# A change to a kernel

A Trainium2 kernel in Tile. Each change is traced through the code before it is run; then its result is given, and at the end why.

## The inputs

From the reference program:

~~~python
D_MODEL = 1024
BATCH = 1
SEQ = 512
DEPTH = 1
DEC_BATCH = 8
DEC_SEQ = 8
PAST_LEN = 1024
PAGE_SIZE = 128
CHUNK = 128
A_WIDTH = D_MODEL
A_GROUPS = 8
A_GDIM = A_WIDTH // A_GROUPS
N_HEADS = 16
HEAD_DIM = 64
N_KV_HEADS = 4
Q_PER_KV = N_HEADS // N_KV_HEADS
WINDOW = 128
N_BUCKETS = 32
MAX_DISTANCE = 128
D_FF = -(-8 * D_MODEL // (3 * 256)) * 256
DEEPNORM_ALPHA = (2 * DEPTH) ** 0.25
DEEPNORM_BETA = (8 * DEPTH) ** -0.25
LN_EPS = 1e-5
NEG_INF = -1e30
O_U = 0
O_V = O_U + A_WIDTH
O_Q = O_V + A_WIDTH
O_K = O_Q + N_HEADS * HEAD_DIM
O_VV = O_K + N_KV_HEADS * HEAD_DIM
O_G = O_VV + N_KV_HEADS * HEAD_DIM
IN_WIDTH = O_G + 2 * D_MODEL
kernel_name = "hybrid_gmlp_swa_sink_decoder_step"
_drawn_inputs = setup_inputs
def setup_inputs(seed: int = 0) -> dict:
    key = jax.random.key(seed)
    ks = jax.random.split(key, 24)
    f32 = jnp.float32
    nrm = lambda k, shp, sc: jax.random.normal(k, shp, f32) * sc
    return {
        "x_prompt": nrm(ks[0], (BATCH, SEQ, D_MODEL), 1.0),
        "x_sample": nrm(ks[1], (DEC_BATCH, DEC_SEQ, D_MODEL), 1.0),
        "cache_swa_k": nrm(ks[2], (DEPTH, DEC_BATCH, WINDOW, N_KV_HEADS, HEAD_DIM), 1.0),
        "cache_swa_v": nrm(ks[3], (DEPTH, DEC_BATCH, WINDOW, N_KV_HEADS, HEAD_DIM), 1.0),
        "rel_bias": nrm(ks[4], (N_BUCKETS, N_HEADS), 0.5),
        "w_in": nrm(ks[5], (DEPTH, D_MODEL, IN_WIDTH), D_MODEL ** -0.5),
        "ln_v_g": 1.0 + nrm(ks[6], (DEPTH, A_WIDTH), 0.05),
        "ln_v_b": nrm(ks[7], (DEPTH, A_WIDTH), 0.02),
        "w_s": nrm(ks[8], (DEPTH, A_GROUPS, CHUNK, CHUNK), CHUNK ** -0.5),
        "b_s": 1.0 + nrm(ks[9], (DEPTH, A_GROUPS, CHUNK), 0.1),
        "sinks": nrm(ks[10], (DEPTH, N_HEADS), 0.5),
        "w_pa": nrm(ks[11], (DEPTH, A_WIDTH, D_MODEL), A_WIDTH ** -0.5),
        "w_pb": nrm(ks[12], (DEPTH, N_HEADS * HEAD_DIM, D_MODEL), (N_HEADS * HEAD_DIM) ** -0.5),
        "w_o": nrm(ks[13], (DEPTH, D_MODEL, D_MODEL), DEEPNORM_BETA * D_MODEL ** -0.5),
        "ln1_g": 1.0 + nrm(ks[14], (DEPTH, D_MODEL), 0.05),
        "ln1_b": nrm(ks[15], (DEPTH, D_MODEL), 0.02),
        "w_gate": nrm(ks[16], (DEPTH, D_MODEL, D_FF), D_MODEL ** -0.5),
        "w_up": nrm(ks[17], (DEPTH, D_MODEL, D_FF), D_MODEL ** -0.5),
        "w_down": nrm(ks[18], (DEPTH, D_FF, D_MODEL), DEEPNORM_BETA * D_FF ** -0.5),
        "ln2_g": 1.0 + nrm(ks[19], (DEPTH, D_MODEL), 0.05),
        "ln2_b": nrm(ks[20], (DEPTH, D_MODEL), 0.02),
    }
def setup_inputs(seed=0):
    import zlib
    import numpy as np
    out = dict(_drawn_inputs(seed))
    spreads = {}
    factors = {'ln_v_b': 2.873,
     'b_s': 3.162,
     'sinks': 27.002,
     'ln1_b': 2.772,
     'ln2_b': 2.951,
     'rel_bias': 3.268}
    for name, (base, spread) in spreads.items():
        noise = np.random.default_rng([zlib.crc32(name.encode()), seed]).standard_normal(out[name].shape)
        drawn = base * np.exp(spread * noise) if base else spread * noise
        out[name] = __import__('jax').numpy.asarray(drawn.astype(out[name].dtype))
    for name, factor in factors.items():
        out[name] = (out[name] * factor).astype(out[name].dtype)
    return out
~~~

## The kernel

This version passes the check below. Parts that the changes do not touch are left out, as marked.

~~~python
import math
from contextlib import ExitStack
import numpy as np
import concourse.bacc as bacc
import concourse.bass as bass
import concourse.tile as tile
from concourse import mybir
from concourse.bass_utils import run_bass_kernel_spmd
F32 = mybir.dt.float32
F32R = mybir.dt.float32r
I32 = mybir.dt.int32
AF = mybir.ActivationFunctionType
ALU = mybir.AluOpType
AX = mybir.AxisListType
P = 128
D = 1024
KC = D // P
NP = 512
NS = 64
NT = NP + NS
HB = NT // 2
NB = NP // P
H = 16
HD = 64
G = 4
DB = 8
DS = 8
W = 128
SK = W + DS
DFF = 2816
FC = DFF // P
# ... lines 32 to 34 left out
NBKT = 32
# ... lines 36 to 38 left out
    half = NBKT // 2
# ... lines 40 to 52 left out
    col = W + np.arange(DS * SK)
# ... lines 54 to 58 left out
HALVES = ((0, 0, HB), (1, HB, NT))
EARLY = ((0, 0, 2 * P), (1, 2 * P, NT))
class Builder:
    def __init__(self, ctx, tc, I, O):
        self.tc, self.nc, self.I, self.O = tc, tc.nc, I, O
        pool = lambda name, bufs, **k: ctx.enter_context(tc.tile_pool(name=name, bufs=bufs, **k))
        self.pk = pool("pk", 1)
        self.px = pool("px", 1)
        self.pc = pool("pc", 22)
        self.pr = pool("pr", 5)
        self.ps_ = pool("psg", 4)
        self.pt = pool("pt", 2)
        self.praw = pool("praw", 3)
        self.phi = pool("phi", 4)
        self.plo = pool("plo", 4)
# ... lines 74 to 79 stand in the diff
        return self.pr.tile([P] + shape, dt, tag="r", name=name)
    def SG(self, name):
        return self.ps_.tile([P, NT], F32, tag="sg", name=name)
    def PS(self, name):
        return self.pp.tile([P, 2, 512], F32, tag="ps", name=name)
    def bank(self, name):
        return self.pb.tile([P, 512], F32, tag="b", name=name)
    def ST(self, n, name):
        return self.pst.tile([P, n], F32, tag=name, name=name)
    def split(self, hi, lo, src):
        self.nc.scalar.copy(out=hi, in_=src)
        return self.nc.vector.tensor_tensor(out=lo, in0=src, in1=hi.bitcast(F32), op=ALU.subtract)
    def fetch(self, n, parts=1):
        while len(self.raws) <= min(n, self.I["wall"].shape[0] - 1):
            i = len(self.raws)
            raw = self.praw.tile([P, 1024], F32, tag="raw", name=f"raw{i}")
            for w in range(parts):
                s = slice(w * 1024 // parts, (w + 1) * 1024 // parts)
                self.nc.sync.dma_start(out=raw[:, s], in_=self.I["wall"][i][:, s])
            self.raws.append(raw)
    def convert(self, n, parts=1, roomy=()):
        while len(self.pieces) <= min(n, self.I["wall"].shape[0] - 1):
            i = len(self.pieces)
            self.fetch(i + 2)
            if i in roomy:
                hi, lo = (self.C([1024], F32R, f"{x}{i}") for x in ("hi", "lo"))
            else:
                hi = self.phi.tile([P, 1024], F32R, tag="hi", name=f"hi{i}")
                lo = self.plo.tile([P, 1024], F32R, tag="lo", name=f"lo{i}")
            for w in range(parts):
                s = slice(w * 1024 // parts, (w + 1) * 1024 // parts)
                self.last_split = self.split(hi[:, s], lo[:, s], self.raws[i][:, s])
            self.pieces.append((hi, lo))
    def unit(self, a, parts=1, ahead=1):
        n = self.unit_no
        self.unit_no += 1
        self.convert(n + ahead, parts)
        f = lambda t: t.rearrange("p (a b) -> p a b", a=a)
        return tuple(f(t) for t in self.pieces[n])
    def weight_group(self):
# ... lines 120 to 130 stand in the diff
            k = len(ops)
            hi = self.phi.tile([P, 1024], F32R, tag="hi", name=f"ghi{n}_{k}")
            lo = self.plo.tile([P, 1024], F32R, tag="lo", name=f"glo{n}_{k}")
            self.last_split = self.split(hi[:, :w], lo[:, :w], src[:, :w])
            for i, x in enumerate(names):
                ops[x] = tuple(q(y, i).rearrange("p (c m) -> p c m", c=4) for y in (hi, lo))
        sub = lambda e, out, x, y: e.tensor_tensor(out=out, in0=x, in1=y, op=ALU.subtract)
        def sums():
# ... lines 139 to 153 stand in the diff
            xh, xl = act(c)
            on = {} if first else {"skip_group_check": True}
            self.mm(out, wh[:, c], xh, first and c == 0, False, **on)
            self.mm(out, wh[:, c], xl, False, False, **on)
            self.mm(out, wl[:, c], xh, False, last and c == 3, **on)
    def mm(self, out, l, r, start, stop, **more):
        self.last_mm = self.nc.tensor.matmul(out, l, r, start=start, stop=stop, **more)
    def fm(self, ps, u, act, blocks=HALVES, ks=range(KC)):
        wh, wl = u
        for k in ks:
            xh, xl = act(k)
            for w, xs in ((wh, (xh, xl)), (wl, (xh,))):
                for b, t0, t1 in blocks:
                    for i, x in enumerate(xs):
                        self.mm(
                            (ps[b] if isinstance(ps, list) else ps[:, b])[:, : t1 - t0], w[:, k, :], x[:, t0:t1],
                            k == 0 and w is wh and i == 0, k == KC - 1 and w is wl,
                        )
    def tm(self, out, act, wh, wl, t, first, last):
        xh, xl, xs = act
        if t < NB:
            s = slice(t * P, (t + 1) * P)
            self.mm(out, xh[:, s], wh, first, False)
            self.mm(out, xh[:, s], wl, False, False)
            self.mm(out, xl[:, s], wh, False, last)
        else:
            self.mm(out, xs, wh, first, False)
            self.mm(out, xs, wl, False, last)
# ... lines 182 to 184 left out
    def stats(self, st, z, n, half):
        if half == 0:
            st = self.pst.tile([P, 12], F32, tag="lnst", name="lnst", bufs=6)
        self.nc.vector.bn_stats(
            out=st[:n, 6 * half : 6 * half + 6], in_=z[:n, 512 * half : 512 * half + 512])
        return st
    def layer_norm(self, st, z, n, g, b):
        nc = self.nc
        mv = self.ST(2, "lnmv")
        r = self.ST(1, "lnr")
        nc.vector.bn_aggr(out=mv[:n], in_=st[:n].rearrange("p (a b) -> p a b", a=2))
        self.rstd(mv, r, n)
        nc.vector.scalar_tensor_tensor(
            out=z[:n], in0=z[:n], scalar=mv[:n, 0:1], in1=g[:n], op0=ALU.subtract, op1=ALU.mult)
        nc.vector.scalar_tensor_tensor(
            out=z[:n], in0=z[:n], scalar=r[:n], in1=b[:n], op0=ALU.mult, op1=ALU.add)
    def bcast(self, dst, src):
        self.nc.sync.dma_start(out=dst, in_=src.to_broadcast([P, src.shape[-1]]))
    def build(self):
        psum = lambda name, bufs: self.tc.tile_pool(
            name=name, bufs=bufs, space=bass.MemoryType.PSUM, reuse_waits="tile")
# ... lines 206 to 217 stand in the diff
        nc = self.nc
        self.ident = self.pk.tile([P, P], F32, name="ident")
        ones = self.SG("ones")
        nc.gpsimd.memset(ones[:, :P], 1.0)
        nc.vector.memset(ones[:, P : P + 1], 1.0)
        nc.scalar.copy(out=ones[:, P + 1 : P + 2], in_=ones[:, P : P + 1])
        nc.gpsimd.affine_select(
            out=self.ident[:], in_=ones[:, :P], pattern=[[1, P]], compare_op=ALU.is_equal,
# ... lines 226 to 231 left out
        ps = self.bank("warm")
        for _ in range(10):
            self.mm(ps, z[:, :P], z[:], True, True)
    def load_x(self):
        nc, xT = self.nc, self.I["xT"]
# ... lines 237 to 239 left out
        self.fetch(0, parts=2)
# ... lines 241 to 247 left out
    def xact(self, k):
        return self.X[:, k, :NT], self.X[:, k, NT:]
# ... lines 250 to 301 left out
        nc.scalar.copy(out=self.kraw[:, c, :], in_=ps[:, 1, HB - 192 : HB])
# ... lines 303 to 322 left out
    def values(self, between):
# ... lines 324 to 328 left out
        for t in range(NB + 1):
# ... lines 330 to 344 left out
            else:
                nc.scalar.copy(out=vout[:NS, 256:512], in_=o[NS:])
                nc.vector.tensor_tensor(
                    out=self.avS[:NS], in0=o[:NS], in1=vout[:NS, 256:512], op=ALU.add)
                self.new_rows("swa_v_sample", self.avS)
    def new_rows(self, name, rows):
        o = self.O[name]
        for b in range(DB):
            self.nc.sync.dma_start(out=o[b, W - DS :], in_=rows[DS * b : DS * b + DS])
# ... lines 354 to 365 stand in the diff
        nc = self.nc
        q0 = n * P
        sc = self.PS(f"sc{g}_{n}")
        for r in range(4):
            q = self.qs[2 * g + r // 2][:, r % 2, q0 : q0 + P]
            s = slice(q0 - P if n else 0, q0 + P if n else 2 * P)
            o = sc[:, r // 2, 256 * (r % 2) : 256 * (r % 2) + 256]
            self.mm(o, q, self.kt[g][:, 0, s], True, False)
            self.mm(o, q, self.kt[g][:, 1, s], False, True)
# ... lines 375 to 387 left out
        st = self.ST(16, "att")
        nm, rs, es, rec = (st[:, 4 * i : 4 * i + 4] for i in range(4))
        nc.vector.tensor_reduce(out=nm, in_=sel, axis=AX.X, op=ALU.max, negate=True)
        sg = self.sinks[:, 4 * g : 4 * g + 4]
# ... lines 392 to 405 left out
        po = self.bank(f"pT{g}_{n}")
# ... lines 407 to 409 left out
        pt = self.R([2, 512], F32R, f"pt{g}_{n}")
# ... lines 411 to 413 left out
        pc = self.R([2, 512], F32R, f"pc{g}_{n}")
# ... lines 415 to 423 left out
        po = self.bank(f"po{g}_{n}")
# ... lines 425 to 429 left out
        nc.scalar.copy(out=bot[:HD, :512], in_=po[HD:])
# ... lines 431 to 451 left out
    def sample_scores(self, kc):
        nc = self.nc
        S = self.C([DB, SK], F32, "samS")
# ... lines 455 to 466 left out
        st = self.ST(32, "satt")
# ... lines 468 to 474 left out
        nc.scalar.activation(out=es, in_=nm, func=AF.Exp, bias=self.sink_p[:, 0:1])
        nc.vector.tensor_tensor(out=rs, in0=rs, in1=es, op=ALU.add)
        nc.vector.reciprocal(out=rec, in_=rs)
        nc.vector.tensor_tensor(
            out=S[:], in0=S[:], in1=rec.unsqueeze(2).to_broadcast([P, DB, SK]), op=ALU.mult)
        return S
    def sample_turn(self, S):
        nc = self.nc
        f32c = lambda s, n: self.C(s, F32, n)
# ... lines 484 to 505 stand in the diff
            for b in range(DB):
                self.mm(o[:, b], vc[b // 4][:, b % 4, HD * g : HD * g + HD], pT[:, b, 32 * g : 32 * g + 32],
                        False, b == DB - 1)
        for g, o in enumerate(outs):
            for r in range(4):
                i = r % 2
                dst = self.yB[g][HD * i : HD * i + HD, r // 2, NP:].rearrange("p (b t) -> p b t", b=DB)
                src = o.rearrange("p b (r t) -> p b r t", r=4)[:, :, r]
# ... lines 514 to 517 left out
    def projections_and_attention(self):
        nc = self.nc
        self.X = self.px.tile([P, KC, 2 * NT], F32R, tag="x", name="X")
        self.XS = self.C([KC, P], F32R, "XS")
        misc = self.misc = self.C([1152], F32, "misc")
        self.kraw = misc[:, :384].rearrange("p (c t) -> p c t", c=2)
        self.Z = self.C([G, 4, 32], F32, "Z")
        self.kt, self.qs, self.u, self.T = [], {}, [], []
# ... lines 526 to 529 left out
        tiles = [self.PS(f"ps0_{c}") for c in range(2)]
# ... lines 531 to 553 left out
        self.yB = []
# ... lines 555 to 560 left out
        for i, (g, n) in enumerate(blocks):
# ... lines 562 to 573 left out
            waiting = g, n, turned
# ... lines 575 to 582 left out
        S, vc = self.sample
        turned = self.sample_turn(S)
        self.sample_rest = lambda: self.sample_values(vc, *turned)
    def run(self, gen):
        for _ in gen:
            pass
    def column_tile(self, kind, c):
        ps = self.PS(f"ps{kind}{c}")
        u = self.unit(KC)
        self.fm(ps, u, self.xact, ks=range(7))
        yield
        self.fm(ps, u, self.xact, ks=range(7, KC))
# ... lines 595 to 604 left out
    def small_tables(self):
        nc, misc = self.nc, self.misc
        self.cmask = misc[:, 384:512].bitcast(I32)
        one = self.SG("one")
# ... lines 609 to 617 left out
        self.bcast(self.sinks, self.I["sinks"])
        nc.sync.dma_start(out=self.sink_p[:, 0:1], in_=self.I["sinks_p"])
        nc.gpsimd.tensor_scalar_mul(self.nsinks, self.sinks, -1.0)
        nc.gpsimd.tensor_scalar_mul(self.sink_p[:, 1:2], self.sink_p[:, 0:1], -1.0)
        m = one[:, 256:264]
        nc.gpsimd.affine_select(
            out=m, in_=one[:, :DB], pattern=[[-DS, DB]], compare_op=ALU.is_ge, fill=0.0, base=0,
            channel_multiplier=1)
# ... lines 626 to 637 stand in the diff
        lnb = self.C([D], F32, "lnvb")
        self.bcast(lng[:], self.I["ln_v_g"])
        self.bcast(lnb[:], self.I["ln_v_b"])
        ws = self.C([8, P], F32, "ws")
        nc.sync.dma_start(out=ws[:], in_=self.I["wsT"])
        nc.gpsimd.affine_select(
            out=ws[:], in_=ws[:], pattern=[[0, 8], [1, P]], compare_op=ALU.is_ge, fill=0.0, base=0,
# ... lines 645 to 651 stand in the diff
                out=wd[DS * b : DS * b + DS, :, DS * b : DS * b + DS], in_=self.I["wsT"][:DS, :, :DS])
        nc.gpsimd.affine_select(
            out=wd[:NS], in_=wd[:NS], pattern=[[0, 8], [1, NS]], compare_op=ALU.is_ge, fill=0.0, base=0,
# ... lines 655 to 753 stand in the diff
        nc.scalar.copy(out=t[:, :NT], in_=src[:])
        nc.vector.tensor_tensor(
            out=t[:, NT + NS :], in0=src[:, :NP], in1=t[:, :NP].bitcast(F32), op=ALU.subtract)
        nc.vector.tensor_tensor(
            out=t[:, NT : NT + NS], in0=src[:, NP:], in1=t[:, NP:NT].bitcast(F32), op=ALU.subtract)
        return t
    def tmact(self, t):
        return t[:, :NP], t[:, NT + NS :], t[:, NP : NP + 2 * NS]
    def residual(self, t, z, acc, s):
        nc = self.nc
        if t < NB:
            return nc.vector.scalar_tensor_tensor(
                out=z[:, s], in0=z[:, s], scalar=ALPHA, in1=acc, op0=ALU.mult, op1=ALU.add)
        else:
            low = self.SG("low")
            nc.scalar.copy(out=low[:NS, :512], in_=acc[NS:])
            nc.vector.scalar_tensor_tensor(
                out=z[:NS, s], in0=z[:NS, s], scalar=ALPHA, in1=low[:NS, :512], op0=ALU.mult, op1=ALU.add)
            return nc.vector.tensor_tensor(out=z[:NS, s], in0=z[:NS, s], in1=acc[:NS], op=ALU.add)
    def output_projection(self):
        nc = self.nc
        lng = self.C([D], F32, "ln1g")
        lnb = self.C([D], F32, "ln1b")
# ... lines 777 to 782 left out
        self.x1T = self.px.tile([P, KC, 2 * NT], F32R, tag="x", name="x1T")
        self.x1raw = [[self.C([4 * HB], F32, f"x1raw{a}{c}") for c in range(2)] for a in range(2)]
        acc = self.accumulators("o0")
        for n in range(4):
            wh, wl = self.unit(2, ahead=int(n < 3))
            for t in range(NB + 1):
                for i in range(2):
                    k = 2 * n + i
                    self.tm(acc[t], self.tmact(self.m[k]), wh[:, i], wl[:, i], t, k == 0, k == KC - 1)
        st = [None] * (NB + 1)
        rows = [P] * NB + [NS]
        for t in range(NB + 1):
            self.residual(t, z[t], acc[t], slice(0, 512))
            st[t] = self.stats(None, z[t], rows[t], 0)
        n = self.unit_no
        self.convert(n + 6, roomy=range(n, n + 4))
        us = [self.unit(2) for _ in range(4)]
# ... lines 800 to 807 stand in the diff
            for c in range(2):
                src = pt[c][:, : 4 * n].rearrange("p (k t) -> p k t", k=4)
                for a in range(2):
                    t0, t1 = max(t * P, a * HB), min(t * P + n, a * HB + HB)
                    if t0 < t1:
                        nc.scalar.copy(
                            out=self.x1raw[a][c].rearrange("p (k t) -> p k t", k=4)[:, :, t0 - a * HB : t1 - a * HB],
                            in_=src[:, :, t0 - t * P : t1 - t * P])
                hi = self.x1T[:, 4 * c : 4 * c + 4, t * P : t * P + n]
                lo = self.x1T[:, 4 * c : 4 * c + 4, NT + t * P : NT + t * P + n]
# ... lines 818 to 828 stand in the diff
                    self.layer_norm(st[n], z[n], rows[n], lng, lnb)
            if i in (2, 3):
                turn(order[i - 2])
        self.turn = turn
        self.x1 = z
    def ffn(self):
        nc = self.nc
        x1T = self.x1T
        act = lambda k: (x1T[:, k, :NT], x1T[:, k, NT:])
        self.h = []
        self.hraw = [self.C([2, NT], F32, "hraw0")]
        us = [self.unit(KC, ahead=0) for _ in range(4)]
        ps = [[self.bank(f"ffn0_{i}_{b}") for b in range(2)] for i in range(4)]
        spare = [p[1] for p in ps]
        turns = [(2, (spare[0], spare[3])), (NB, (spare[1][:, :256], spare[1][:, 256:])),
                 (3, (spare[0], spare[2]))]
        for i in range(4):
            self.fm(ps[i], us[i], act, blocks=EARLY[:1])
            if i < 3:
                self.turn(*turns[i])
        for i in range(4):
            self.fm(ps[i], us[i], act, blocks=EARLY[1:])
            if i % 2:
                sg = self.SG(f"silu{i // 2}")
                for b, t0, t1 in EARLY:
                    s = slice(t0, t1)
# ... lines 855 to 875 stand in the diff
        tt = lambda e, out, x, y, op: e.tensor_tensor(out=out, in0=x, in1=y, op=op)
        tt(nc.vector, a22, a21, a22, ALU.add)
        tt(nc.gpsimd, a21, a11, a21, ALU.subtract)
        tt(nc.vector, a11, a22, a11, ALU.subtract)
        tt(nc.vector, a12, a12, a11, ALU.subtract)
        out = []
        for i, src in ((0, a22), (1, a11), (3, a12), (2, a21)):
            hi, lo = (self.C([4, HB], F32R, f"S{i}{x}") for x in "hl")
            f = lambda t: t.rearrange("p c t -> p (c t)")
# ... lines 885 to 935 stand in the diff
            self.h.append(self.stacked(self.hraw[j // 2][:, j % 2], f"h{j}"))
    def ffn_down(self):
        nc = self.nc
        lng = self.px.tile([P, 2, D], F32, tag="x", name="ln2")
        self.bcast(lng[:, 0], self.I["ln2_g"])
        self.bcast(lng[:, 1], self.I["ln2_b"])
        nu = FC // 2
        banks = lambda name, n: [self.bank(f"{name}_{i}") for i in range(n)]
# ... lines 944 to 956 stand in the diff
            self.residual(t, self.x1[t], acc[t], slice(0, 512))
            st[t] = self.stats(None, self.x1[t], rows[t], 0)
        *acc, spare = banks("d1", NB + 2)
        t3 = [acc[NB - 1][:, :256], spare[:, :256]]
        last = 4
        for n in range(nu - last):
            wh, wl = self.unit(2)
# ... lines 964 to 973 left out
        us = [self.unit(2) for _ in range(last)]
        def rest(t, out, c):
            for k in range(2 * (nu - last), FC):
                wh, wl = us[k // 2 - (nu - last)]
                self.tm(out, self.tmact(self.h[k]), wh[:, k % 2, c], wl[:, k % 2, c], t,
                        False, k == FC - 1)
# ... lines 980 to 1018 left out
def _weights(w_in, w_pa, w_pb, w_o, w_gate, w_up, w_down):
    units = []
    def fm(w):
        units.append(w.reshape(KC, P, P).transpose(1, 0, 2).reshape(P, 1024))
    def pair(w1, w2):
        b = [w.reshape(2, KC // 2, P, P).transpose(0, 2, 1, 3).reshape(2, P, 512) for w in (w1, w2)]
        units.append(np.concatenate([b[0][0], b[1][0]], 1))
        units.append(np.concatenate([b[1][1], b[0][1]], 1))
    def tm(w):
        n = w.shape[1]
        a = 1024 // n
        w = w.reshape(-1, a, P, n).transpose(0, 2, 1, 3)
        units.extend(w.reshape(-1, P, 1024))
    o_v, o_q, o_k, o_av, o_g = 1024, 2048, 3072, 3328, 3584
    col = lambda o, c: w_in[:, o + P * c : o + P * c + P]
    tm(np.concatenate([col(o_k, 0), col(o_q, 0)], 1))
    fm(col(o_q, 1))
    tm(w_in[:, o_av:o_g])
    fm(col(o_q, 2))
    start = {"q": o_q, "k": o_k, "u": 0, "g": o_g}
    for kind, c in FILLS:
# ... lines 1040 to 1052 stand in the diff
        g, u = (w[:, P * j : P * j + P] for w in (w_gate, w_up))
        if j < 2:
            fm(g)
            fm(u)
        else:
            pair(g, u)
    for i in range(2):
        tm(w_down[:, 512 * i : 512 * i + 512])
# ... lines 1061 to 1095 left out
    I = {
        n: nc.dram_tensor(f"in_{n}_dram", v.shape, mybir.dt.from_np(v.dtype), kind="ExternalInput").ap()
        for n, v in arrays.items()
    }
    O = {
        n: nc.dram_tensor(f"out_{n}_dram", s, F32, kind="ExternalOutput").ap()
        for n, (s, _) in _OUTS.items()
    }
# ... lines 1104 to 1111 left out
~~~

## The check

Each version is built for the chip and then run in the instruction-level simulator with its race detector on. The run must end, and the outputs must be finite and agree with the reference within bounds. A version can fail by a data race, a semaphore race, a deadlock, NaN or inf, wrong values, a read of memory that it has not written, or a refusal by the build. The simulator fills memory that was never written with NaN and refuses most reads of bytes that still belong to an earlier tile. Tile gives a tile its slot at its first write; tiles of one tag take their slots in the order in which the code first writes them, while other ready work may be reordered; a deadlock over slots is found when the kernel is built. The race detector takes semaphore waits and drains, with what follows from them, as order. Queue order serves between TensorE's matmuls and transposes, except in the row-tile case below; on another engine it does not order a compute instruction's write after an earlier compute instruction's read, whatever the distance. It also counts as data races, when nothing orders them, two engines on one PSUM bank and 32-partition quadrant, reads included; two matmuls from different row tiles of one tiling mode into one bank and quadrant; and two Pool instructions in which different Q7 cores both read or both write the same 16 partitions, the cores being counted from each operand's start partition. A wait on an engine's compute instruction covers its earlier compute instructions. Most reads of SBUF or PSUM bytes last written under another tensor's name are refused, padding included.

## Change 1, to the kernel above

~~~diff
--- before.py
+++ after.py
@@ -74,6 +74,7 @@
         self.pst = pool("pst", 4)
         self.pd = pool("pd", 1, space=bass.MemoryType.DRAM)
         self.unit_no, self.raws, self.pieces = 0, [], []
+        self.rest, self.todo, self.spots = None, [], ()
     def C(self, shape, dt, name):
         return self.pc.tile([P] + shape, dt, tag="c", name=name)
     def R(self, shape, dt, name):
@@ -120,11 +121,11 @@
         nc = self.nc
         n = self.unit_no
         self.unit_no += 2
-        self.fetch(n + 2)
+        self.fetch(n + 1)
         q = lambda t, i: t[:, 512 * i : 512 * i + 512]
         a, b = self.raws[n], self.raws[n + 1]
         self.pieces += [None, None]
-        t = self.pt.tile([P, 1536], F32, tag="t", name=f"t{n}")
+        t = self.pt.tile([P, 1024], F32, tag="t", name=f"t{n}")
         ops = {}
         def parts(src, *names):
             w = 512 * len(names)
@@ -139,15 +140,74 @@
             sub(nc.vector, q(t, 0), q(b, 0), q(a, 1))
             sub(nc.vector, q(a, 1), q(a, 1), q(a, 0))
             sub(nc.gpsimd, q(t, 1), q(b, 0), q(a, 1))
-            sub(nc.gpsimd, q(t, 2), q(b, 1), q(t, 1))
-        return {
-            "ops": ops,
-            "sums": sums,
-            "1": lambda: (parts(a, "B11", "T1"), self.fetch(n + 3)),
-            "2": lambda: parts(t, "T3", "T2"),
-            "3": lambda: (parts(b, "B22", "B21"), self.fetch(n + 4)),
-            "4": lambda: parts(t[:, 1024:], "T4"),
+        def step1():
+            parts(a, "B11", "T1")
+            self.fetch(n + 2)
+        def step3():
+            parts(b, "B22", "B21")
+            sub(nc.gpsimd, q(b, 1), q(b, 1), q(t, 1))
+        def step4():
+            parts(b[:, 512:], "T4")
+            self.fetch(n + 5)
+        return {"ops": ops, "sums": sums, "1": step1, "2": lambda: parts(t, "T3", "T2"), "3": step3, "4": step4}
+    def units_ahead(self):
+        one = lambda: self.convert(len(self.pieces))
+        return {"sums": lambda: None, "1": one, "2": one, "3": one}
+    def first_pair(self):
+        self.w = self.weight_group()
+        for x in ("sums", "1", "2", "3"):
+            self.w[x]()
+    def spare(self, spot):
+        if spot in self.spots and self.todo:
+            self.todo.pop(0)()
+    def pair(self, name, left, g, u, first, final, more):
+        nc = self.nc
+        x, y, z = (self.bank(f"{n}{name}")[:, :HB] for n in "xyz")
+        lo, hi = slice(0, HB), slice(HB, NT)
+        w, rest = self.w, self.rest
+        nxt = self.weight_group() if more else self.units_ahead()
+        go = lambda out, n, first=True: self.product(out, w["ops"][n], left[n], first, True)
+        add = lambda t, s, ps: nc.vector.tensor_tensor(out=t[:, s], in0=ps, in1=t[:, s], op=ALU.add)
+        nxt["sums"]()
+        go(x, "B11")
+        nc.scalar.copy(out=g[:, lo], in_=x)
+        self.spare(0)
+        go(z, "T1")
+        nc.scalar.copy(out=u[:, hi], in_=z)
+        nxt["1"]()
+        if rest:
+            rest()
+        w["4"]()
+        self.spare(2)
+        go(x, "T2", False)
+        nc.scalar.copy(out=u[:, lo], in_=x)
+        self.spare(3)
+        go(z, "B22", False)
+        add(u, lo, z)
+        go(y, "B21")
+        add(g, lo, y)
+        first()
+        nxt["3"]()
+        go(x, "T3", False)
+        add(u, hi, x)
+        nxt["2"]()
+        def finish():
+            go(x, "T4", False)
+            final(x)
+        self.rest, self.w = finish, nxt
+    def end_pairs(self):
+        self.rest()
+        self.rest = None
+    @staticmethod
+    def left(x, S):
+        out = {
+            "B11": lambda c: (x[:, c, :HB], x[:, c, NT : NT + HB]),
+            "B21": lambda c: (x[:, 4 + c, :HB], x[:, 4 + c, NT : NT + HB]),
+            "T4": lambda c: (x[:, 4 + c, HB:NT], x[:, 4 + c, NT + HB :]),
         }
+        for n, (hi, lo) in zip(("T1", "T2", "T3", "B22"), S):
+            out[n] = lambda c, hi=hi, lo=lo: (hi[:, c], lo[:, c])
+        return out
     def product(self, out, w, act, first, last):
         wh, wl = w
         for c in range(4):
@@ -206,12 +266,11 @@
         with psum("pp0", 3) as self.pp, psum("pb0", 2) as self.pb:
             self.constants()
             self.projections_and_attention()
-        with psum("pp", 4) as self.pp:
+        with psum("pb", 8) as self.pb:
             self.sample_first()
             self.gmlp()
             self.merge()
             self.output_projection()
-        with psum("pb", 8) as self.pb:
             self.ffn()
             self.ffn_down()
     def constants(self):
@@ -354,12 +413,12 @@
     def key_outputs(self):
         nc = self.nc
         kout = self.SG("kout")
-        ps = self.PS("pskout")
+        ps = self.bank("pskout")
         for c in range(2):
-            nc.tensor.transpose(ps[:, 0, P * c : P * c + P], self.kraw[:, c, :P], self.ident[:])
-            nc.tensor.transpose(ps[:NS, 0, 256 + P * c : 256 + P * c + P], self.kraw[:, c, P:], self.ident[:])
-        nc.scalar.copy(out=kout[:, :256], in_=ps[:, 0, :256])
-        nc.scalar.copy(out=kout[:NS, 256:512], in_=ps[:NS, 0, 256:512])
+            nc.tensor.transpose(ps[:, P * c : P * c + P], self.kraw[:, c, :P], self.ident[:])
+            nc.tensor.transpose(ps[:NS, 256 + P * c : 256 + P * c + P], self.kraw[:, c, P:], self.ident[:])
+        nc.scalar.copy(out=kout[:, :256], in_=ps[:, :256])
+        nc.scalar.copy(out=kout[:NS, 256:512], in_=ps[:NS, 256:512])
         nc.sync.dma_start(out=self.O["swa_k_prompt"], in_=kout[:, :256])
         self.new_rows("swa_k_sample", kout[:, 256:512])
     def attention_scores(self, g, n):
@@ -484,22 +543,23 @@
         pnew = self.SG("pnew")
         nc.vector.tensor_copy(
             out=pnew[:, :NS].rearrange("p (b j) -> p b j", b=DB), in_=S[:, :, W:])
-        ps = self.PS("pst")
-        for b in range(DB):
-            nc.tensor.transpose(ps[:, b // 4, P * (b % 4) : P * (b % 4) + P], S[:, b, :W], self.ident[:])
         pT = f32c([DB, P], "spT")
-        self.turned = nc.scalar.copy(out=pT.rearrange("p (c b) q -> p c (b q)", c=2), in_=ps[:])
-        ps2 = self.PS("pst2")
-        nc.tensor.transpose(ps2[:NS, 0, :P], pnew[:, :NS], self.ident[:])
+        for c in range(2):
+            ps = self.bank(f"pst{c}")
+            for b in range(4):
+                nc.tensor.transpose(ps[:, P * b : P * b + P], S[:, 4 * c + b, :W], self.ident[:])
+            self.turned = nc.scalar.copy(out=pT[:, 4 * c : 4 * c + 4].rearrange("p b q -> p (b q)"), in_=ps)
+        ps2 = self.bank("pst2")
+        nc.tensor.transpose(ps2[:NS, :P], pnew[:, :NS], self.ident[:])
         pN = f32c([DB, P], "spN")
         nc.vector.tensor_tensor(
-            out=pN[:NS], in0=ps2[:NS, 0, :P].unsqueeze(1).to_broadcast([NS, DB, P]),
+            out=pN[:NS], in0=ps2[:NS, :P].unsqueeze(1).to_broadcast([NS, DB, P]),
             in1=self.bmask[:NS].unsqueeze(2).to_broadcast([NS, DB, P]), op=ALU.mult)
         return pT, pN
     def sample_values(self, vc, pT, pN):
         nc = self.nc
-        po = self.PS("pso")
-        outs = [po[:HD, g // 2, 256 * (g % 2) : 256 * (g % 2) + 256].rearrange("p (b q) -> p b q", b=DB)
+        po = [self.bank(f"pso{c}") for c in range(2)]
+        outs = [po[g // 2][:HD, 256 * (g % 2) : 256 * (g % 2) + 256].rearrange("p (b q) -> p b q", b=DB)
                 for g in range(G)]
         for g, o in enumerate(outs):
             self.mm(o, self.avS[:NS, HD * g : HD * g + HD], pN[:NS, :, 32 * g : 32 * g + 32], True, False)
@@ -626,12 +686,6 @@
         nc.gpsimd.affine_select(
             out=self.bmask, in_=m, pattern=[[DS, DB]], compare_op=ALU.is_ge, fill=0.0, base=DS - 1,
             channel_multiplier=-1)
-    def gate(self, ps, j):
-        if j % 2 == 0:
-            self.T.append(self.C([2, NT], F32, f"T{j}"))
-        return self.nc.scalar.activation(
-            out=self.T[j // 2][:, j % 2].rearrange("p (b c) -> p b c", b=2), in_=ps[:, :, :HB],
-            func=AF.Sigmoid)
     def gmlp(self):
         nc = self.nc
         lng = self.C([D], F32, "lnvg")
@@ -645,7 +699,7 @@
             channel_multiplier=-1)
         bs = self.C([8, P], F32, "bs")
         self.bcast(bs.rearrange("p g t -> p (g t)"), self.I["b_s"])
-        wd = self.C([8, NS], F32, "wd")
+        wd = self.pk.tile([P, 8, NS], F32, name="wd")
         nc.gpsimd.memset(wd[:NS], 0.0)
         for b in range(DB):
             nc.sync.dma_start(
@@ -655,99 +709,146 @@
             channel_multiplier=-1)
         v = [self.R([D], F32, f"v{t}") for t in range(NB + 1)]
         st = [None] * (NB + 1)
-        for half in range(2):
+        rows = [P] * NB + [NS]
+        def tile(t, out, u, ks):
+            for k in ks:
+                wh, wl = u[k // 2]
+                self.tm(out, (*self.xact(k), self.XS[:, k, :]), wh[:, k % 2], wl[:, k % 2], t, k == 0, k == KC - 1)
+        def evacuate(t, acc, half):
             s = slice(512 * half, 512 * half + 512)
-            acc = self.accumulators(f"v{half}")
-            for n in range(4):
-                wh, wl = self.unit(2)
-                for t in range(NB + 1):
-                    for i in range(2):
-                        k = 2 * n + i
-                        self.tm(acc[t], (*self.xact(k), self.XS[:, k, :]), wh[:, i], wl[:, i], t, k == 0, k == KC - 1)
-                if n == 0 and half == 0:
-                    self.sample_rest()
-            for t in range(NB):
-                nc.scalar.activation(out=v[t][:, s], in_=acc[t], func=AF.Gelu_apprx_tanh)
-                st[t] = self.stats(st[t], v[t], P, half)
-            low = self.SG(f"vlow{half}")
-            nc.scalar.copy(out=low[:NS, :512], in_=acc[NB][NS:])
-            nc.vector.tensor_tensor(out=low[:NS, :512], in0=acc[NB][:NS], in1=low[:NS, :512], op=ALU.add)
-            nc.scalar.activation(out=v[NB][:NS, s], in_=low[:NS, :512], func=AF.Gelu_apprx_tanh)
-            st[NB] = self.stats(st[NB], v[NB], NS, half)
+            if t < NB:
+                nc.scalar.activation(out=v[t][:, s], in_=acc, func=AF.Gelu_apprx_tanh)
+            else:
+                low = self.SG(f"vlow{half}")
+                nc.scalar.copy(out=low[:NS, :512], in_=acc[NS:])
+                nc.vector.tensor_tensor(out=low[:NS, :512], in0=acc[:NS], in1=low[:NS, :512], op=ALU.add)
+                nc.scalar.activation(out=v[t][:NS, s], in_=low[:NS, :512], func=AF.Gelu_apprx_tanh)
+            st[t] = self.stats(st[t], v[t], rows[t], half)
+        norm = lambda t: self.layer_norm(st[t], v[t], rows[t], lng, lnb)
+        acc = self.accumulators("v0")
+        for n in range(4):
+            u = {n: self.unit(2)}
+            for t in range(NB + 1):
+                tile(t, acc[t], u, (2 * n, 2 * n + 1))
+            if n == 0:
+                self.sample_rest()
+            if n == 1:
+                self.input_sums()
+        for t in range(NB + 1):
+            evacuate(t, acc[t], 0)
         with self.tc.issue_after(self.turned.ins):
             for t in self.u:
                 nc.scalar.activation(out=t[:], in_=t[:], func=AF.Gelu_apprx_tanh)
-        for t in range(NB + 1):
-            n = P if t < NB else NS
-            self.layer_norm(st[t], v[t], n, lng, lnb)
-        nc.sync.dma_start(out=self.O["gmlp_v_sample"], in_=v[NB][:NS])
+        us = [self.unit(2, ahead=int(n < 3)) for n in range(4)]
+        for t in range(3):
+            acc = self.bank(f"acc_v1_{t}")
+            tile(t, acc, us, range(KC))
+            evacuate(t, acc, 1)
+            norm(t)
+        acc = [self.bank(f"acc_v1_{t}") for t in (3, NB)]
+        for k in range(KC):
+            for t in (3, NB):
+                tile(t, acc[t - 3], us, (k,))
+        for t in (3, NB):
+            evacuate(t, acc[t - 3], 1)
         self.v, self.ws, self.wd, self.bs = v, ws, wd, bs
+        self.todo = [lambda: norm(3), lambda: norm(NB)]
+    def input_sums(self):
+        nc = self.nc
+        S = [[self.C([4, HB], F32R, f"X{n}{i}") for i in "hl"] for n in ("S1", "S2", "S4")]
+        tt = lambda e, out, x, y, op: e.tensor_tensor(out=out, in0=x, in1=y, op=op)
+        for c in range(4):
+            p, q = self.SG(f"xr{c}"), self.SG(f"xr{c + 4}")
+            nc.sync.dma_start(out=p[:], in_=self.I["xT"][:, c])
+            nc.sync.dma_start(out=q[:], in_=self.I["xT"][:, c + 4])
+            a11, a21, a12, a22 = p[:, :HB], p[:, HB:], q[:, :HB], q[:, HB:]
+            tt(nc.gpsimd, a22, a21, a22, ALU.add)
+            tt(nc.vector, a11, a22, a11, ALU.subtract)
+            tt(nc.vector, a12, a12, a11, ALU.subtract)
+            for (hi, lo), a in zip(S, (a22, a11, a12)):
+                self.split(hi[:, c], lo[:, c], a)
+        self.XSums = S
+    def input_sum3(self):
+        nc = self.nc
+        hi, lo = self.X[:, :4, HB:NT], self.X[:, :4, NT + HB :]
+        for c in range(4):
+            p = self.SG(f"xs{c}")
+            nc.sync.dma_start(out=p[:], in_=self.I["xT"][:, c])
+            nc.gpsimd.tensor_tensor(out=p[:, HB:], in0=p[:, :HB], in1=p[:, HB:], op=ALU.subtract)
+            self.split(hi[:, c], lo[:, c], p[:, HB:])
+        return hi, lo
     def accumulators(self, name):
-        t = [self.PS(f"acc_{name}_{i}") for i in range(3)]
-        return [t[i // 2][:, i % 2, :] for i in range(NB + 1)]
+        return [self.bank(f"acc_{name}_{i}") for i in range(NB + 1)]
     def spatial_gate(self, g):
         nc = self.nc
         cs = slice(P * g, P * g + P)
-        ps = self.PS(f"sgu{g}")
+        ps, pn = (self.bank(f"sgu{g}_{i}") for i in range(2))
         for c in range(NB):
-            self.mm(ps[:, 0, P * c : P * c + P], self.v[c][:, cs], self.ws[:, g], True, True)
-        self.mm(ps[:, 1, :NS], self.v[NB][:NS, cs], self.wd[:NS, g], True, True)
-        y = self.SG(f"ya{g}")
-        f = lambda a: a.rearrange("p (c t) -> p c t", c=NB)
-        nc.vector.tensor_tensor(
-            out=f(y[:, :NP]), in0=f(ps[:, 0]), in1=self.bs[:, g].unsqueeze(1).to_broadcast([P, NB, P]),
-            op=ALU.add)
-        f = lambda a: a.rearrange("p (b t) -> p b t", b=DB)
-        nc.vector.tensor_tensor(
-            out=f(y[:, NP:]), in0=f(ps[:, 1, :NS]),
-            in1=self.bs[:, g, :DS].unsqueeze(1).to_broadcast([P, DB, DS]), op=ALU.add)
-        nc.vector.tensor_tensor(out=y[:], in0=y[:], in1=self.u[g // 2][:, g % 2], op=ALU.mult)
-        t = self.C([2, NT], F32R, f"yA{g}")
-        self.split(t[:, 0], t[:, 1], y[:])
-        return t
+            self.mm(ps[:, P * c : P * c + P], self.v[c][:, cs], self.ws[:, g], True, True)
+        self.mm(pn[:, :NS], self.v[NB][:NS, cs], self.wd[:NS, g], True, True)
+        u = self.u[g // 2][:, g % 2]
+        bs = self.bs[:, g]
+        for out, tok, bias, n in ((ps, slice(0, NP), bs, NB), (pn[:, :NS], slice(NP, NT), bs[:, :DS], DB)):
+            f = lambda a: a.rearrange("p (c t) -> p c t", c=n)
+            nc.vector.tensor_tensor(
+                out=f(out), in0=f(out), in1=bias.unsqueeze(1).to_broadcast([P, n, bias.shape[1]]), op=ALU.add)
+            nc.vector.tensor_tensor(out=u[:, tok], in0=out, in1=u[:, tok], op=ALU.mult)
     def merge(self):
         nc = self.nc
-        half = lambda a: a.rearrange("p (b c) -> p b c", b=2)
-        def gate(j, name, sg):
-            ps = self.PS(f"ps{name}{j}")
-            self.fm(ps, self.unit(KC), self.xact)
-            return nc.scalar.activation(out=half(sg), in_=ps[:, :, :HB], func=AF.Sigmoid)
+        for t in self.T:
+            nc.scalar.activation(out=t[:], in_=t[:], func=AF.Sigmoid)
+        left = self.left(self.X, (*self.XSums[:2], self.input_sum3(), self.XSums[2]))
+        self.first_pair()
+        T = [self.T[0][:, i] for i in range(2)]
+        gB = []
+        yA, yB = [], []
+        def part(dst, src, pool, name):
+            t = pool([2, NT], F32R, name)
+            self.split(t[:, 0], t[:, 1], src)
+            dst.append(t)
+        def gates(i, g, u, more):
+            def final(x):
+                self.copied = nc.scalar.activation(out=g[:, HB:], in_=x, func=AF.Sigmoid)
+                nc.scalar.activation(out=u[:], in_=u[:], func=AF.Sigmoid)
+            first = lambda: nc.scalar.activation(out=g[:, :HB], in_=g[:, :HB], func=AF.Sigmoid)
+            self.pair(f"g{i}", left, g, u, first, final, more)
+        self.todo += [self.key_outputs] + [lambda g=g: self.spatial_gate(g) for g in range(8)]
+        self.todo += [lambda g=g: part(yA, self.u[g // 2][:, g % 2], self.R, f"yA{g}") for g in range(4)]
+        self.spots = (2, 3)
+        with self.tc.manual_schedule():
+            for i in range(7):
+                if i in (3, 4):
+                    g, u = (self.SG(f"gb{i}_{k}") for k in range(2))
+                else:
+                    t = self.C([2, NT], F32, f"T{i}")
+                    g, u = t[:, 0], t[:, 1]
+                (T if i < 3 else gB).extend((g, u))
+                gates(i, g, u, i < 6)
+        for w in self.todo:
+            w()
+        self.todo, self.spots = [], ()
+        self.end_pairs()
+        for g in range(len(yA), 8):
+            part(yA, self.u[g // 2][:, g % 2], self.C, f"yA{g}")
         def product(j, name, y):
-            ps = self.PS(f"ps{name}{j}")
+            ps = [self.bank(f"ps{name}{j}_{b}") for b in range(2)]
             self.fm(ps, self.unit(KC), lambda k: (y[k][:, 0], y[k][:, 1]))
             return ps
-        yA = []
-        for t in self.T:
-            nc.scalar.activation(out=t[:], in_=t[:], func=AF.Sigmoid)
-        for j in range(2, 8):
-            ps = self.PS(f"psga{j}")
-            self.fm(ps, self.unit(KC), self.xact)
-            copied = self.gate(ps, j)
-            if j == 2:
-                self.key_outputs()
-            for g in range(len(yA), min(8, max(0, 3 * j - 10))):
-                yA.append(self.spatial_gate(g))
-        T = [t[:, i] for t in self.T for i in range(2)]
+        def times(ps, x, out):
+            for b, t0, t1 in HALVES:
+                nc.vector.tensor_tensor(out=out[:, t0:t1], in0=ps[b][:, :HB], in1=x[:, t0:t1], op=ALU.mult)
         for j in range(8):
-            ps = product(j, "pa", yA)
-            with self.tc.issue_after(self.last_split.ins):
-                nc.vector.tensor_tensor(out=half(T[j]), in0=ps[:, :, :HB], in1=half(T[j]), op=ALU.mult)
-        with self.tc.issue_after(copied.ins):
+            times(product(j, "pa", yA), T[j], T[j])
+        with self.tc.issue_after(self.copied.ins):
             for n, src in (("swa_k_sample", "cache_k"), ("swa_v_sample", "cache_v")):
                 nc.scalar.dma_start(out=self.O[n][:, : W - DS], in_=self.I[src][:, DS:])
-        yB = []
         for j in range(8):
-            t = self.C([2, NT], F32R, f"yBs{j}")
-            self.split(t[:, 0], t[:, 1], self.yB[j // 2][:, j % 2])
-            yB.append(t)
+            part(yB, self.yB[j // 2][:, j % 2], self.C, f"yBs{j}")
         self.m = []
         for j in range(8):
-            sg = self.SG(f"gb{j}")
-            gate(j, "gb", sg[:])
-            ps = product(j, "pb", yB)
-            nc.vector.tensor_tensor(out=half(sg[:]), in0=ps[:, :, :HB], in1=half(sg[:]), op=ALU.mult)
-            nc.gpsimd.tensor_tensor(out=sg[:], in0=sg[:], in1=T[j], op=ALU.add)
-            self.m.append(self.stacked(sg, f"m{j}"))
+            times(product(j, "pb", yB), gB[j], gB[j])
+            nc.gpsimd.tensor_tensor(out=gB[j][:], in0=gB[j][:], in1=T[j], op=ALU.add)
+            self.m.append(self.stacked(gB[j], f"m{j}"))
     def stacked(self, src, name):
         nc = self.nc
         t = self.C([2 * NT], F32R, name)
@@ -800,8 +901,7 @@
         def turn(t, pt=None):
             n = rows[t]
             if pt is None:
-                pt = self.PS(f"x1t{t}")
-                pt = pt[:, 0], pt[:, 1]
+                pt = [self.bank(f"x1t{t}_{c}") for c in range(2)]
             for k in range(KC):
                 nc.tensor.transpose(
                     pt[k // 4][:, n * (k % 4) : n * (k % 4) + n], z[t][:n, P * k : P * k + P], self.ident[:n, :n])
@@ -818,11 +918,11 @@
                 self.split(hi, lo, src)
         order = (0, 1, 2, NB, 3)
         for i, t in enumerate(order):
-            ps = self.PS(f"acc_o1_{t}")
+            ps = self.bank(f"acc_o1_{t}")
             for k in range(KC):
                 wh, wl = us[k // 2]
-                self.tm(ps[:, 0], self.tmact(self.m[k]), wh[:, k % 2], wl[:, k % 2], t, k == 0, k == KC - 1)
-            summed = self.residual(t, z[t], ps[:, 0], slice(512, 1024))
+                self.tm(ps, self.tmact(self.m[k]), wh[:, k % 2], wl[:, k % 2], t, k == 0, k == KC - 1)
+            summed = self.residual(t, z[t], ps, slice(512, 1024))
             self.stats(st[t], z[t], rows[t], 1)
             for n in order[max(0, i - 1) : i] + (order[4:] if i == 4 else ()):
                 with self.tc.issue_after(summed.ins):
@@ -855,21 +955,14 @@
                     nc.scalar.activation(out=sg[:, s], in_=ps[i - 1][b][:, : t1 - t0], func=AF.Silu)
                     nc.vector.tensor_tensor(
                         out=self.hraw[0][:, i // 2, s], in0=ps[i][b][:, : t1 - t0], in1=sg[:, s], op=ALU.mult)
-        S = self.combinations()
-        left = {
-            "B11": lambda c: (x1T[:, c, :HB], x1T[:, c, NT : NT + HB]),
-            "B21": lambda c: (x1T[:, 4 + c, :HB], x1T[:, 4 + c, NT : NT + HB]),
-            "T4": lambda c: (x1T[:, 4 + c, HB:NT], x1T[:, 4 + c, NT + HB :]),
-        }
-        for x, (hi, lo) in zip(("T1", "T2", "T3", "B22"), S):
-            left[x] = lambda c, hi=hi, lo=lo: (hi[:, c], lo[:, c])
-        w = self.weight_group()
-        for x in ("sums", "1", "2", "3"):
-            w[x]()
-        self.rest = None
+        left = self.left(x1T, self.combinations())
+        self.first_pair()
+        self.spots = (3,)
         with self.tc.manual_schedule():
             for j in range(2, FC):
-                w = self.ffn_group(j, w, left, j + 1 == FC)
+                if j >= FC - 3:
+                    self.todo.append(lambda n=j - FC + 4: self.stack_h(n))
+                self.ffn_pair(j, left)
     def combinations(self):
         nc = self.nc
         (a11, a12), (a21, a22) = self.x1raw
@@ -885,51 +978,17 @@
             self.split(f(hi), f(lo), src)
             out.append((i, (hi, lo)))
         return [x for _, x in sorted(out, key=lambda o: o[0])]
-    def ffn_group(self, j, w, left, last):
-        nc = self.nc
-        x, y, z = (self.bank(f"{n}{j}")[:, :HB] for n in "xyz")
+    def ffn_pair(self, j, left):
+        nc = self.nc
         g, u = self.SG(f"g{j}"), self.SG(f"u{j}")
-        lo, hi = slice(0, HB), slice(HB, NT)
-        nxt = None if last else self.weight_group()
-        prepare = (lambda k: None) if last else (lambda k: nxt[k]())
-        ops = w["ops"]
-        go = lambda out, n, first=True: self.product(out, ops[n], left[n], first, True)
-        add = lambda t, s, ps: nc.vector.tensor_tensor(out=t[:, s], in0=ps, in1=t[:, s], op=ALU.add)
+        if j % 2 == 0:
+            self.hraw.append(self.C([2, NT], F32, f"hraw{j}"))
+        h = self.hraw[-1][:, j % 2]
         silu = lambda s, src: nc.scalar.activation(out=g[:, s], in_=src, func=AF.Silu)
-        rest = self.rest
-        prepare("sums")
-        go(x, "B11")
-        nc.scalar.copy(out=g[:, lo], in_=x)
-        go(z, "T1")
-        nc.scalar.copy(out=u[:, hi], in_=z)
-        prepare("1")
-        if rest:
-            rest()
-        w["4"]()
-        go(x, "T2", False)
-        nc.scalar.copy(out=u[:, lo], in_=x)
-        go(z, "B22", False)
-        add(u, lo, z)
-        go(y, "B21")
-        add(g, lo, y)
-        silu(lo, g[:, lo])
-        prepare("3")
-        go(x, "T3", False)
-        add(u, hi, x)
-        prepare("2")
-        if j % 2 == 0:
-            if j + 2 < FC:
-                self.hraw.append(self.C([2, NT], F32, f"hraw{j}"))
-            else:
-                t = self.pt.tile([P, 1536], F32, tag="t", name=f"hraw{j}")
-                self.hraw.append(t[:, : 2 * NT].rearrange("p (a b) -> p a b", a=2))
-        h = self.hraw[-1][:, j % 2]
-        def finish():
-            go(x, "T4", False)
-            silu(hi, x)
+        def final(x):
+            silu(slice(HB, NT), x)
             nc.vector.tensor_tensor(out=h, in0=u[:], in1=g[:], op=ALU.mult)
-        self.rest = finish
-        return nxt
+        self.pair(f"f{j}", left, g, u, lambda: silu(slice(0, HB), g[:, :HB]), final, j + 1 < FC)
     def stack_h(self, n):
         while len(self.h) < min(n, FC):
             j = len(self.h)
@@ -944,13 +1003,13 @@
         acc = banks("d0", NB + 1)
         for n in range(nu):
             wh, wl = self.unit(2)
-            self.stack_h(2 * n + 6)
+            self.stack_h(2 * n + 4)
             for t in range(NB + 1):
                 for i in range(2):
                     k = 2 * n + i
                     self.tm(acc[t], self.tmact(self.h[k]), wh[:, i], wl[:, i], t, k == 0, k == FC - 1)
             if n == 0:
-                self.rest()
+                self.end_pairs()
         st = [None] * (NB + 1)
         rows = [P] * NB + [NS]
         for t in range(NB + 1):
@@ -1040,13 +1099,11 @@
         fm(col(start[kind], c))
     for i in range(2):
         tm(w_in[:, o_v + 512 * i : o_v + 512 * i + 512])
-    for j in range(2, 8):
-        fm(col(o_g, j))
-    for j in range(8):
-        fm(w_pa[:, P * j : P * j + P])
-    for j in range(8):
-        fm(col(o_g + D, j))
-        fm(w_pb[:, P * j : P * j + P])
+    for j in range(2, 16, 2):
+        pair(col(o_g, j), col(o_g, j + 1))
+    for w in (w_pa, w_pb):
+        for j in range(8):
+            fm(w[:, P * j : P * j + P])
     for i in range(2):
         tm(w_o[:, 512 * i : 512 * i + 512])
     for j in range(FC):
~~~

### Trace

1. Hunks in order.
- `__init__`: adds `rest`, `todo`, `spots`.
- `weight_group`: fetches n+1, n+2, n+5; tile `t` shrinks to 1024 columns; T4 is formed in place in `b`.
- New `units_ahead`, `first_pair`, `spare`, `pair`, `end_pairs`, `left`.
- `build`: pool `pb` (8 slots, tag "b") replaces `pp` from `sample_first` on.
- `key_outputs`, `sample_turn`, `sample_values`: `PS` becomes `bank`.
- `gate` is removed; `wd` moves to `pk`.
- `gmlp`: half 1 runs per tile; new `input_sums`, `input_sum3`.
- `spatial_gate`: adds in PSUM, multiplies into `u`.
- `merge`: 7 gate pairs under `manual_schedule`; tags "c", "sg", "r".
- `turn`, `acc_o1`: banks. `ffn`, `ffn_down`: `pair`, `stack_h`. `_weights`: paired gate columns.

2. Tag "raw" (3 slots). Do the new fetches wait on their own readers? In `pair` i, `nxt` has units n, n+1. `step1` fetches n+2, which takes the slot of raw n, the `a` of `nxt`. Its last split is `parts(a, "B11", "T1")`, issued just before. That split needs a "hi" slot, not raw n+2, so the DMA simply waits. `w["4"]` has n_w = n-2 and fetches n_w+5 = n+3, which takes the slot of raw n-1, the `b` of `w`; `w["4"]` has just split it. At the start of the next pair, `fetch(n + 1)` finds both present. The ring turns.

3. T4 value. Old: t2 = b1 - t1. New: `parts(b, "B22", "B21")` reads `b`, then `sub(nc.gpsimd, q(b, 1), q(b, 1), q(t, 1))` writes the same difference in place. `sums` wrote t1 earlier. Tile orders the Pool write after both readers of the tile. The value is unchanged.

4. Left operands. `combinations` gives S0 = a21+a22, S1 = a11-a21, S2 = S0-a11, S3 = a12-S2, zipped to T1, T2, T3, B22.
- `input_sums` stores a22 = a21+a22, a11 = S0-a11, a12 = a12-S2, so `XSums` = (S0, S2, S3).
- `merge` passes `(*self.XSums[:2], self.input_sum3(), self.XSums[2])` = (S0, S2, S1, S3). FFN passes the sorted list.
- Rechecking the sort: the pairs are `(0, a22), (1, a11), (3, a12), (2, a21)`. Index 1 is a11 = S0-a11 and index 2 is a21 = a11-a21. The FFN order is (a22, a11, a21, a12), the same as `merge`. The suspected swap came from the labels above and is not in the code.

5. `input_sum3` overwrites `X[:, :4, HB:NT]` and `X[:, :4, NT + HB :]`. `left` reads `:HB` of chunks 0-3 and all of chunks 4-7. The gmlp matmuls read X earlier, and Tile orders the write after them. The `gate` call of `xact` in `merge` is gone, so no printed reader follows.

6. Banks in `gmlp`. `acc` holds 5; `sample_values` takes 2 more at n == 0, total 7. In `sample_values`, group g completes at `b == DB - 1` before g+1 starts, going by the nesting shown. Half 1 banks are evacuated one by one. The count stays within 8.

7. Banks in `pair`. x, y, z plus the previous x (held until `finish`) make 4; `spatial_gate` adds 2, `key_outputs` 1. Reopening x with `first=False` after a ScalarE copy relies on the written-bits, which the Trainium skill, "PSUM — Partial Sum Buffer", says only TensorE changes. The `go` sequence accumulates onto bits set by `go(x, "B11")`. Each reader shares the tile, so Tile serialises it.

8. The todo order. The list is norm3, norm4, key_outputs, sg0-7, yA0-3: 15 items. Spots (2, 3) over 7 pairs give 14 pops:
- pair 0: norm3, norm4; pair 1: key_outputs, sg0; pair 2: sg1, sg2
- pair 3: sg3, sg4; pair 4: sg5, sg6; pair 5: sg7, yA0; pair 6: yA1, yA2
- yA3 runs in `for w in self.todo`.
Norms precede every gate. Tag "r" has 5 slots, held by v0-v4 until sg7; yA0 comes after sg7, so slots are free.

9. Tag "sg" (4 slots). `kout` in pair 1 is released by its DMAs. Pairs 3 and 4 take `gb3_0, gb3_1, gb4_0, gb4_1`: all 4, held until `stacked(gB[j])`. Is another "sg" tile written in between? `spatial_gate` no longer has `y`, `part` uses "r" or "c", and `stacked` uses "c". gB[0..3] are those four tiles, freed at j = 0..3 before `low` in `residual`. No cycle here.

10. Tag "c" (22 slots) at pair 6. Printed holders: T[0] 1, T0-2 3, T5-6 2, XSums 6, u 4 (u0 can free after yA1), misc until `bmask` and `kraw` are read, yB 4 if they use "c". ws, bs, lng, lnb are free by sg7. Peak at pair 5 start: 1+3+1+6+4+4+2 = 21. The allocations of `u`, `yB` and `T[0]` are left out, so the total cannot be closed. After the pairs XSums frees 6 and yA4-7 take 4. yBs0-7 follow the release of yA and u: T 4, gB 2, yB 4 falling, yBs 8, then m 8 while T frees. That is about 22 at most; no certain overflow shows.

11. Removed lines in `gmlp`. The old code ran `layer_norm` for all tiles and then `nc.sync.dma_start(out=self.O["gmlp_v_sample"], in_=v[NB][:NS])`. The diff removes that DMA. Does any added line write the output? `norm` is only `self.layer_norm(...)`. `self.todo = [lambda: norm(3), lambda: norm(NB)]` adds no store. `evacuate`, `spatial_gate`, `merge` and `key_outputs` name only `swa_k_prompt`, `swa_k_sample` and `swa_v_sample`. No added line contains `gmlp_v_sample`. The `_OUTS` table has no hunk, so the output is still declared and never written. The simulator fills unwritten memory with NaN; no kernel instruction reads these bytes, so the NaN stands in the output at comparison.

12. Unit order. `_weights` gives 7 pairs (14 units), 8 `w_pa`, 8 `w_pb`. `merge` uses `first_pair` plus 6 `weight_group` calls, then 8 + 8 `unit` calls. `ahead=int(n < 3)` keeps `pieces` aligned before `self.pieces += [None, None]`. `units_ahead` converts 3 pieces without moving `unit_no`; the counts agree.

13. "hi" ring (4 slots) in the last pair. Writes: P0 (step "1"), T4, P1, P2. P0 takes the slot of [B11,T1] of `w`, already used. T4 takes the previous T4's slot, freed by `rest()`. P1 takes a slot after the B21 use; the order of `pair` ("1","4","3","2") is carried from `ffn_group`, where, past the first group, each write follows the last `go` on the slot four back. P2 follows `go(x, "T3", False)`.

14. FFN. `stack_h(n)` for n = 1, 2, 3 runs at j = 19, 20, 21 and reads hraw0 and hraw2, long written. In `ffn_down`, `stack_h(2 * n + 4)` covers k = 2n+1; h21 is stacked at n = 9, after `end_pairs` at n = 0. Tag "c" at j = 20: S 8, hraw 10, h tiles, and x1 if it uses "c"; the tag of `z` is left out.

15. Weighing. A slot deadlock on tag "c" would come first, at build, but the printed lines leave it only possible. The riskiest new access, the X overwrite, is ordered by Tile's tracking. The dropped store of `gmlp_v_sample` is certain on every schedule. The forecast is a run that ends with NaN in that output.

Verdict before the run: it produces NaN or inf (chance of passing: 4 in 100).

### Result

The version deadlocked.

~~~text
DeadlockException: Deadlock detected!
Tile h21_8462 (needed by I-8463, InstTensorCopy from kernel.py::855) is waiting for a slot of tag 'c' of pool 'pc' (bufs=22); all of that tag's slots are held by h0_7762, h10_8248, h11_8252, h12_8290, h13_8294, h14_8332, h15_8336, h16_8374, h17_8378, h18_8416, h19_8420, h1_7890, h20_8458, h2_8013, h3_8076, h4_8122, h5_8126, h6_8164, h7_8168, h8_8206, h9_8210, hraw20_7817.
Tile hi126_8634 (needed by I-8636, InstTensorCopy from kernel.py::91) is waiting for a slot of tag 'hi' of pool 'phi' (bufs=4); all of that tag's slots are held by hi122_8454, hi123_8496, hi124_8554, hi125_8594.
Tile raw129_8672 (needed by I-8673, InstDMACopy from kernel.py::99) is waiting for a slot of tag 'raw' of pool 'praw' (bufs=3); all of that tag's slots are held by raw126_8552, raw127_8592, raw128_8632.
Tile d1_3_8549 (needed by I-8576, InstMatmult from kernel.py::220) is waiting for a slot of tag 'b' of pool 'pb' (bufs=8); all of that tag's slots are held by d0_0_8071, d0_1_8072, d0_2_8073, d0_3_8074, d0_4_8075, d1_0_8546, d1_1_8547, d1_2_8548.
If the tiles on a line above must be live at the same time, raise bufs= for their tag or give some of them another tag.
  line 1166, in kernel: nc = program(arrays)
  line 1161, in program: with tile.TileContext(nc) as tc, ExitStack() as ctx:
~~~

## Trying a fix

The tag "c" line lists 22 holders: h0 to h20, which are 21 tiles, plus hraw20. The waiting tile is h21, whose only source is `hraw20`, so that slot cannot free before h21 has one. The other lines (hi126, raw129, d1_3) follow from the stalled d0 products. The old `ffn_group` put the last raw pair in tag "t"; the change shrank that tile to 1024 columns and now runs `self.hraw.append(self.C([2, NT], F32, f"hraw{j}"))` for j = 20 too. A repair can hold the last two rows outside "c". Their own "sg" tiles `g` serve: the product may overwrite `g` in place, without more space, whereas widening "t" costs SBUF. Trace step 11's dropped `gmlp_v_sample` store is a second fault, restored after `norm(NB)`.

~~~diff
--- before.py
+++ after.py
@@ -753,5 +753,8 @@
             evacuate(t, acc[t - 3], 1)
         self.v, self.ws, self.wd, self.bs = v, ws, wd, bs
-        self.todo = [lambda: norm(3), lambda: norm(NB)]
+        def norm_sample():
+            norm(NB)
+            nc.sync.dma_start(out=self.O["gmlp_v_sample"], in_=v[NB][:NS])
+        self.todo = [lambda: norm(3), norm_sample]
     def input_sums(self):
         nc = self.nc
@@ -982,7 +985,11 @@
         nc = self.nc
         g, u = self.SG(f"g{j}"), self.SG(f"u{j}")
-        if j % 2 == 0:
-            self.hraw.append(self.C([2, NT], F32, f"hraw{j}"))
-        h = self.hraw[-1][:, j % 2]
+        if j >= FC - 2:
+            self.hraw.append(g)
+            h = g[:]
+        else:
+            if j % 2 == 0:
+                self.hraw.append(self.C([2, NT], F32, f"hraw{j}"))
+            h = self.hraw[-1][:, j % 2]
         silu = lambda s, src: nc.scalar.activation(out=g[:, s], in_=src, func=AF.Silu)
         def final(x):
@@ -993,5 +1000,6 @@
         while len(self.h) < min(n, FC):
             j = len(self.h)
-            self.h.append(self.stacked(self.hraw[j // 2][:, j % 2], f"h{j}"))
+            src = self.hraw[j // 2][:, j % 2] if j < FC - 2 else self.hraw[j - FC]
+            self.h.append(self.stacked(src, f"h{j}"))
     def ffn_down(self):
         nc = self.nc
~~~

At h21 tag "c" holds h0 to h20 and no raw tile, so it reaches exactly 22. Tag "sg" holds g20, u20, g21 and u21 at most, its 4 slots; both u tiles free after their products, and `low` comes later with two slots open. The restored store reads v4 after its norm and before yA tiles reuse "r". The risk left is a race or wrong value elsewhere in the large change, which the build fault hid. Chance of passing: 82 in 100.

The patched version passed the check.

The run confirms that both patched places together pass the check; the patched version was not run on a chip. It does not prove the hunk that restores the store, which no run tested alone. The patch cures the deadlock. It gives up two "sg" slots until h20 and h21 are stacked. A wider "t" tile was the place before the change.

## Why change 1 failed

A slot is freed only after its tile's last use, for an `h` tile its last reader, by the code and the message. Every `h` tile is read in the `d0` pass and again in the `d1` pass, so none leaves "c" early. The `else` of `if j + 2 < FC` kept the last raw pair out of "c". For the store, the check's rule decides: memory never written is filled with NaN, and outputs must be finite.

On a chip. The build stops while the instructions are being ordered, so no program exists and nothing reaches a chip.

The trace in hindsight. Step 14 counted tag "c" only at j = 20 and stopped at "the tag of `z` is left out". It noted "h21 is stacked at n = 9" but made no count there. The printed lines suffice without `z`: the 22 `h` tiles and the raw pair make 23 against 22, since the `d1` pass, over the second 512 columns of `w_down`, still needs every `h` (its loop body for h0 to h13 is left out; `rest` prints the reads of h14 to h21).

No step listed the removed branch that put the last `hraw` in `self.pt`; step 1 records only that `t` shrinks. Step 15 is therefore false in saying "the printed lines leave it only possible": the deadlock was certain and comes at build.

Step 11 holds: no added line stores `gmlp_v_sample`. The patched version restores that store. The NaN that its absence would give was not seen in a run, because the build stopped first.

To carry over. When a change deletes a special case that placed one tile in another pool, recount the tag that now receives it at each point where one of its tiles is first written, the last one included. Include the source tile still being read and every tile that a later pass reads again.
